# A change to a kernel

A Trainium2 kernel in Tile. Each change is traced through the code before it is run; then its result is given, and at the end why.

## The inputs

From the reference program:

~~~python
D_MODEL = 1024
BATCH = 1
SEQ = 1024
DEPTH = 1
D_MIX = D_MODEL
D_HYENA = D_MIX // 2
D_ATTN = D_MIX - D_HYENA
HEAD_DIM = 64
N_Q_HEADS = D_ATTN // HEAD_DIM
N_KV_HEADS = N_Q_HEADS // 4
GQA_GROUP = N_Q_HEADS // N_KV_HEADS
WINDOW = 128
BLOCK = 128
ROPE_THETA = 10000.0
HYENA_ORDER = 2
SHORT_CONV = 3
FILTER_EMB = 33
FILTER_HIDDEN = 64
N_DIRS = 2
DECAY_TARGET = 1e-2
FAST_DECAY_PCT = 0.3
SLOW_DECAY_PCT = 1.5
EPS = 1e-6
N_HY_PROJ = (HYENA_ORDER + 1) * D_HYENA
D_KV = N_KV_HEADS * HEAD_DIM
D_IN = N_HY_PROJ + D_HYENA + D_ATTN + 2 * D_KV + D_ATTN
kernel_name = "hymba_hyena_swa_hybrid_encoder"
F32 = jnp.float32
_drawn_inputs = setup_inputs
def setup_inputs(seed: int = 0) -> dict:
    key = jax.random.key(seed)
    ks = jax.random.split(key, 24)
    nrm = lambda k, shape, s: jax.random.normal(k, shape, F32) * s
    return {
        'x': nrm(ks[0], (BATCH, SEQ, D_MODEL), 1.0),
        'norm_g': 1.0 + nrm(ks[1], (DEPTH, D_MODEL), 0.02),
        'w_in': nrm(ks[2], (DEPTH, D_MODEL, D_IN), D_MODEL ** -0.5),
        'conv_w': nrm(ks[3], (DEPTH, SHORT_CONV, N_HY_PROJ), SHORT_CONV ** -0.5),
        'conv_b': nrm(ks[4], (DEPTH, N_HY_PROJ), 0.01),
        'filt_w1': nrm(ks[5], (DEPTH, FILTER_EMB, FILTER_HIDDEN), FILTER_EMB ** -0.5),
        'filt_b1': nrm(ks[6], (DEPTH, FILTER_HIDDEN), 0.1),
        'filt_w2': nrm(ks[7], (DEPTH, FILTER_HIDDEN, FILTER_HIDDEN), FILTER_HIDDEN ** -0.5),
        'filt_b2': nrm(ks[8], (DEPTH, FILTER_HIDDEN), 0.1),
        'filt_w3': nrm(ks[9], (DEPTH, FILTER_HIDDEN, FILTER_HIDDEN), FILTER_HIDDEN ** -0.5),
        'filt_b3': nrm(ks[10], (DEPTH, FILTER_HIDDEN), 0.1),
        'filt_w4': nrm(ks[11], (DEPTH, FILTER_HIDDEN, HYENA_ORDER * N_DIRS * D_HYENA), FILTER_HIDDEN ** -0.5),
        'filt_sin_freq': 1.0 + nrm(ks[12], (DEPTH, FILTER_HIDDEN), 0.02),
        'hyena_bias': nrm(ks[13], (DEPTH, HYENA_ORDER, D_HYENA), 1.0),
        'q_norm_g': 1.0 + nrm(ks[14], (DEPTH, HEAD_DIM), 0.02),
        'k_norm_g': 1.0 + nrm(ks[15], (DEPTH, HEAD_DIM), 0.02),
        'attn_sink': nrm(ks[16], (DEPTH, N_Q_HEADS), 0.5),
        'hy_out_norm_g': 1.0 + nrm(ks[17], (DEPTH, D_HYENA), 0.02),
        'attn_out_norm_g': 1.0 + nrm(ks[18], (DEPTH, D_ATTN), 0.02),
        'w_out': nrm(ks[19], (DEPTH, D_MIX, D_MODEL), D_MIX ** -0.5),
    }
def setup_inputs(seed=0):
    import zlib
    import numpy as np
    out = dict(_drawn_inputs(seed))
    spreads = {}
    factors = {'filt_sin_freq': 4.912,
     'q_norm_g': 8.0,
     'k_norm_g': 8.0,
     'attn_sink': 8.0,
     'hy_out_norm_g': 35.867,
     'attn_out_norm_g': 34.316,
     'conv_b': 4.243}
    for name, (base, spread) in spreads.items():
        noise = np.random.default_rng([zlib.crc32(name.encode()), seed]).standard_normal(out[name].shape)
        drawn = base * np.exp(spread * noise) if base else spread * noise
        out[name] = __import__('jax').numpy.asarray(drawn.astype(out[name].dtype))
    for name, factor in factors.items():
        out[name] = (out[name] * factor).astype(out[name].dtype)
    return out
~~~

## The kernel

This version passes the check below.

~~~python
import math
from contextlib import ExitStack
import numpy as np
import concourse.bass as bass
import concourse.tile as tile
from concourse import mybir
F32 = mybir.dt.float32
F32R = mybir.dt.float32r
BF16 = mybir.dt.bfloat16
I32 = mybir.dt.int32
AF = mybir.ActivationFunctionType
ALU = mybir.AluOpType
AX = mybir.AxisListType
PSUM = bass.MemoryType.PSUM
DRAM = bass.MemoryType.DRAM
P = 128
S = 1024
DM = 1024
R8 = 8
CH = 128
NEG = -1.0e30
EPS = 1e-6
NG, NF, NM, NT = 3, 3, 2, 1
PREP, LAG = 1, 10
XL, WR, SHARE0 = 2, 2, 6
SHARE = (1.1, 1.1, 1.1, 1.1)
RT = math.sqrt(0.5)
TWO_PI_A = 6.28125
TWO_PI_B = 2.0 * math.pi - 6.28125
MAGIC = 12582912.0
def view(ap, off, dims):
    return bass.AP(
        tensor=ap.tensor, offset=ap.offset + off, ap=[list(ap.ap[0])] + [list(d) for d in dims]
    )
class Kernel:
    def __init__(self, tc, a, out, dbg=None):
        self.tc, self.nc, self.a, self.out = tc, tc.nc, a, out
        self.dbg = dbg or {}
        self.n = 0
    def dump(self, name, ap):
        if name in self.dbg:
            self.nc.sync.dma_start(self.dbg[name], ap)
    def nm(self, s):
        self.n += 1
        return f"{s}_{self.n}"
    def rsqrt(self, pool, ssq, n, inv_n, steps=None):
        nc = self.nc
        v = pool.tile([P, n], F32, tag=f"rsv{n}", name=self.nm("rsv"))
        vh = pool.tile([P, n], F32, tag=f"rsh{n}", name=self.nm("rsh"))
        t = pool.tile([P, n], F32, tag=f"rst{n}", name=self.nm("rst"))
        y = pool.tile([P, n], F32, tag=f"rsy{n}", name=self.nm("rsy"))
        V = nc.vector
        ops = [
            lambda: V.tensor_scalar(out=v, in0=ssq, scalar1=inv_n, scalar2=EPS, op0=ALU.mult, op1=ALU.add),
            lambda: V.tensor_scalar(
                out=vh, in0=ssq, scalar1=-0.5 * inv_n, scalar2=-0.5 * EPS, op0=ALU.mult, op1=ALU.add
            ),
            lambda: V.tensor_scalar(
                out=y.bitcast(I32), in0=v.bitcast(I32), scalar1=-0.5, scalar2=float(0x5F3759DF),
                op0=ALU.mult, op1=ALU.add,
            ),
        ]
        if n == 1:
            newton = [lambda: V.tensor_scalar(out=t, in0=y, scalar1=y, scalar2=vh, op0=ALU.mult, op1=ALU.mult)]
        else:
            newton = [
                lambda: V.tensor_tensor(out=t, in0=y, in1=y, op=ALU.mult),
                lambda: V.tensor_tensor(out=t, in0=t, in1=vh, op=ALU.mult),
            ]
        newton.append(lambda: V.scalar_tensor_tensor(out=y, in0=t, scalar=1.5, in1=y, op0=ALU.add, op1=ALU.mult))
        ops += 3 * newton
        if steps is None:
            for f in ops:
                f()
        else:
            steps += ops
        return y
    def constants(self, cp):
        nc, a = self.nc, self.a
        self.ident = cp.tile([P, P], F32, name="ident")
        nc.sync.dma_start(self.ident, a["ident"])
        self.identr = cp.tile([P, P], F32R, name="identr")
        nc.scalar.copy(self.identr, self.ident)
        self.identb = cp.tile([P, P], BF16, name="identb")
        nc.scalar.copy(self.identb, self.ident)
        self.conv_w = cp.tile([P, 12, 3], F32, name="conv_w")
        nc.sync.dma_start(self.conv_w, a["conv_w"])
        self.conv_b = cp.tile([P, 12], F32, name="conv_b")
        nc.sync.dma_start(self.conv_b, a["conv_b"])
        self.gn = cp.tile([P, 8], F32, name="gn")
        nc.sync.dma_start(self.gn, a["out_g"])
        self.gx = cp.tile([P, 8], F32, name="gx")
        nc.scalar.dma_start(self.gx, a["norm_g"])
        self.ones = cp.tile([P, P], F32, name="ones")
        nc.vector.memset(self.ones, 1.0)
        self.zssq = cp.tile([P, 4, 8], F32, name="zssq")
    def load_x(self, xp):
        self.xt = []
        for h in range(2):
            xt = xp.tile([P, 8, 512], F32, tag="x", name=self.nm("x"), bufs=2)
            for k in range(0, 8, 2):
                self.nc.sync.dma_start(xt[:, k : k + 2], self.a["x_t"][h][:, k : k + 2])
            self.xt.append(xt)
    def prepare_x(self, h, xp, ps):
        nc = self.nc
        V = nc.vector
        xt = self.xt[h]
        acc = xp.tile([P, 512], F32, tag="xa", name=self.nm("xa"))
        for k in range(8):
            sq = xp.tile([P, 512], F32, tag="xsq", name=self.nm("xsq"), bufs=3)
            if k == 0:
                nc.scalar.activation(acc, xt[:, k], AF.Square)
            else:
                nc.scalar.activation(sq, xt[:, k], AF.Square)
                V.tensor_tensor(out=acc, in0=acc, in1=sq, op=ALU.add)
        pt = ps.tile([P, 4, 2], F32, tag="g", name=self.nm("xss"))
        for t in range(4):
            nc.tensor.matmul(
                pt[:, t, 0:1], acc[:, t * P : (t + 1) * P], self.ones[:, 0:1], start=True, stop=True
            )
        rstd = self.rsqrt(xp, pt[:, :, 0:1].rearrange("p a b -> p (a b)"), 4, 1.0 / DM)
        row = ps.tile([P, 512], F32, tag="g", name=self.nm("xr"))
        for t in range(4):
            dg = xp.tile([P, P], F32, tag="dg", name=self.nm("dg"), bufs=2)
            V.tensor_scalar(out=dg, in0=self.ident, scalar1=rstd[:, t : t + 1], scalar2=None, op0=ALU.mult)
            nc.tensor.matmul(row[:, t * P : (t + 1) * P], self.ones, dg, start=True, stop=True)
        sl = slice(512 * h, 512 * h + 512)
        for k in range(8):
            V.scalar_tensor_tensor(
                out=xt[:, k], in0=xt[:, k], scalar=self.gx[:, k : k + 1], in1=row, op0=ALU.mult, op1=ALU.mult
            )
            hi = self.h_hi[:, k, sl]
            nc.scalar.copy(hi, xt[:, k])
            e = nc.gpsimd if k % XL == XL - 1 else V
            e.tensor_tensor(out=self.h_lo[:, k, sl], in0=xt[:, k], in1=hi.bitcast(F32), op=ALU.subtract)
    def project(self, ct, evac):
        nc = self.nc
        raw = self.wp.tile([P, 8, P], F32, tag="wraw", name=self.nm("wraw"))
        nc.sync.dma_start(raw, self.a["w_in"][ct])
        hi = self.wp.tile([P, 8, P], F32R, tag="whi", name=self.nm("whi"))
        lo = self.wp.tile([P, 8, P], F32R, tag="wlo", name=self.nm("wlo"))
        nc.scalar.copy(hi, raw)
        self.wlo_engine.tensor_tensor(out=lo, in0=raw, in1=hi.bitcast(F32), op=ALU.subtract)
        for h in range(2):
            pt = self.pj.tile([P, 512], F32, tag="proj", name=self.nm("proj"))
            sl = slice(512 * h, 512 * h + 512)
            for k in range(8):
                nc.tensor.matmul(pt, hi[:, k], self.h_hi[:, k, sl], start=k == 0, stop=False)
                nc.tensor.matmul(pt, hi[:, k], self.h_lo[:, k, sl], start=False, stop=False)
                nc.tensor.matmul(pt, lo[:, k], self.h_hi[:, k, sl], start=False, stop=k == 7)
            evac(h, pt)
            yield 5.2
    def hyena_tile(self, n, s, sp, ps):
        nc = self.nc
        ct = 4 * n + s
        raw = sp.tile([P, S], F32, tag="raw", name=self.nm("hraw"))
        sc = sp.tile([P, S], F32, tag="sc", name=self.nm("hsc"))
        def evac(h, pt):
            nc.scalar.copy(raw[:, 512 * h : 512 * h + 512], pt)
        yield from self.project(ct, evac)
        w = self.conv_w
        nc.gpsimd.tensor_scalar(
            out=sc, in0=raw, scalar1=w[:, ct, 1:2], scalar2=self.conv_b[:, ct : ct + 1],
            op0=ALU.mult, op1=ALU.add,
        )
        for o, i, j in ((slice(1, S), slice(0, S - 1), 0), (slice(0, S - 1), slice(1, S), 2)):
            nc.vector.scalar_tensor_tensor(
                out=sc[:, o], in0=raw[:, i], scalar=w[:, ct, j : j + 1], in1=sc[:, o],
                op0=ALU.mult, op1=ALU.add,
            )
        taps = sc.rearrange("p (b a) -> p a b", a=8)
        u = raw.rearrange("p (a c) -> p a c", a=8)
        for h in range(2):
            pt = ps.tile([P, 4, P], F32, tag="g", name=self.nm("uT"))
            for k in range(4):
                t = 4 * h + k
                nc.tensor.transpose(pt[:, k, :], taps[:, t], self.ident)
            nc.scalar.copy(u[:, 4 * h : 4 * h + 4, :], pt)
        nc.sync.dma_start(self.hy[n, s], u)
    def gate_tile(self, c, sp):
        nc = self.nc
        raw = sp.tile([P, S], F32, tag="raw", name=self.nm("graw"))
        def evac(h, pt):
            nc.scalar.activation(raw[:, 512 * h : 512 * h + 512], pt, AF.Silu)
        yield from self.project((12 if c < 4 else 18) + c, evac)
        nc.scalar.mul(raw, raw, self.gn[:, c : c + 1])
        nc.sync.dma_start(self.gt[:, c], raw)
    def rope_table(self, qk, ap):
        nc, a = self.nc, self.a
        gq = ap.tile([P, 2, 64], F32, tag="gq", name=self.nm("gq"), bufs=2)
        nc.scalar.dma_start(gq, a["qk_g"][qk].partition_broadcast(P))
        tab = ap.tile([P, 2, 8, 64], F32, tag="tab", name=self.nm("tab"), bufs=2)
        nc.scalar.dma_start(tab, a["rope"])
        for cs in range(2):
            nc.vector.tensor_tensor(
                out=tab[:, cs], in0=tab[:, cs], in1=view(gq[:, cs], 0, [[0, 8], [1, 64]]), op=ALU.mult
            )
        return tab
    def pair_weights(self, p, ap):
        nc = self.nc
        hi = ap.tile([P, 2, 8, P], F32R, tag="phi", name=self.nm("phi"))
        lo = ap.tile([P, 2, 8, P], F32R, tag="plo", name=self.nm("plo"))
        for c in range(2):
            raw = self.wp.tile([P, 8, P], F32, tag="wraw", name=self.nm("praw"))
            nc.sync.dma_start(raw, self.a["w_in"][16 + 2 * p + c])
            nc.scalar.copy(hi[:, c], raw)
            self.wlo_engine.tensor_tensor(out=lo[:, c], in0=raw, in1=hi[:, c].bitcast(F32), op=ALU.subtract)
        return hi, lo
    def qkv_half(self, p, w, tab, half, sp, ap):
        nc = self.nc
        V = nc.vector
        hi, lo = w
        raw = sp.tile([P, S], F32, tag="raw", name=self.nm("qraw"))
        for n in range(2):
            pt = self.pj.tile([P, 2, 2, P], F32, tag="proj", name=self.nm("qkv"))
            for b in range(2):
                j = 4 * half + 2 * n + b
                tok = slice(j * P, (j + 1) * P)
                for k in range(8):
                    hh, hl = self.h_hi[:, k, tok], self.h_lo[:, k, tok]
                    nc.tensor.matmul(pt[:, b], hh, hi[:, :, k], start=k == 0, stop=False)
                    nc.tensor.matmul(pt[:, b], hh, lo[:, :, k], start=False, stop=False)
                    nc.tensor.matmul(pt[:, b], hl, hi[:, :, k], start=False, stop=k == 7)
            nc.scalar.copy(raw[:, 512 * n : 512 * n + 512], pt.rearrange("p a b c -> p (a b c)"))
            yield 5.2
        nh = 4 if p < 2 else 2
        x = raw.rearrange("p (j h d) -> p j h d", j=4, h=4)[:, :, 0:nh]
        m = sp.tile([P, S], F32, tag="sc", name=self.nm("qm"))
        m = view(m, 0, [[nh * 64, 4], [64, nh], [1, 64]])
        nc.scalar.activation(m, x, AF.Square)
        ssq = ap.tile([P, 4 * nh], F32, tag=f"qssq{nh}", name=self.nm("qssq"))
        V.tensor_reduce(out=ssq, in_=view(m, 0, [[64, 4 * nh], [1, 64]]), axis=AX.X, op=ALU.add)
        r = self.rsqrt(ap, ssq, 4 * nh, 1.0 / 64)
        if p < 2:
            V.tensor_scalar(out=r, in0=r, scalar1=0.125, scalar2=None, op0=ALU.mult)
        V.tensor_tensor(out=x, in0=x, in1=view(r[:], 0, [[nh, 4], [1, nh], [0, 64]]), op=ALU.mult)
        tab = tab[:, :, 4 * half : 4 * half + 4]
        for d in range(2):
            V.tensor_tensor(
                out=m[:, :, :, 32 * d : 32 * d + 32], in0=x[:, :, :, 32 - 32 * d : 64 - 32 * d],
                in1=view(tab[:, 1], 32 * d, [[64, 4], [0, nh], [1, 32]]), op=ALU.mult,
            )
        V.tensor_tensor(out=x, in0=x, in1=view(tab[:, 0], 0, [[64, 4], [0, nh], [1, 64]]), op=ALU.mult)
        V.tensor_tensor(out=x, in0=x, in1=m, op=ALU.add)
        dst = self.qd[4 * half : 4 * half + 4, :, 256 * p : 256 * p + 256].rearrange("j r c -> r j c")
        nc.sync.dma_start(dst, raw.rearrange("p (j c) -> p j c", j=4))
        yield 0.0
    def filter_mlp(self, mp, keep, ps):
        nc, a = self.nc, self.a
        zT = mp.tile([66, 512], F32, name="zT")
        nc.scalar.dma_start(zT, a["zT"])
        w1 = mp.tile([66, P], F32, name="w1")
        w23 = mp.tile([P, 2, P], F32, name="w23")
        nc.vector.memset(w1, 0.0)
        nc.vector.memset(w23, 0.0)
        fb = mp.tile([P, 4], F32, name="fb")
        for h in range(2):
            r = slice(64 * h, 64 * h + 64)
            nc.scalar.dma_start(w1[33 * h : 33 * h + 33, r], a["filt_w1"])
            nc.scalar.dma_start(w23[r, 0, r], a["filt_w2"])
            nc.scalar.dma_start(w23[r, 1, r], a["filt_w3"])
            nc.scalar.dma_start(fb[r, :], a["filt_b"])
        V = nc.vector
        h = None
        for l in range(3):
            pt = ps.tile([P, 512], F32, tag="g", name=self.nm("mlp"))
            if l == 0:
                nc.tensor.matmul(pt, w1, zT, start=True, stop=True)
            else:
                nc.tensor.matmul(pt, w23[:, l - 1, :], h, start=True, stop=True)
            y = mp.tile([P, 512], F32, tag="my", name=self.nm("my"))
            k = mp.tile([P, 512], F32, tag="mk", name=self.nm("mk"))
            V.tensor_scalar(
                out=y, in0=pt, scalar1=fb[:, l : l + 1], scalar2=fb[:, 3:4], op0=ALU.add, op1=ALU.mult
            )
            V.tensor_scalar(
                out=k, in0=y, scalar1=1.0 / (2.0 * math.pi), scalar2=MAGIC, op0=ALU.mult, op1=ALU.add
            )
            V.tensor_scalar(out=k, in0=k, scalar1=-MAGIC, scalar2=None, op0=ALU.add)
            V.scalar_tensor_tensor(out=y, in0=k, scalar=-TWO_PI_A, in1=y, op0=ALU.mult, op1=ALU.add)
            V.scalar_tensor_tensor(out=y, in0=k, scalar=-TWO_PI_B, in1=y, op0=ALU.mult, op1=ALU.add)
            V.tensor_scalar(
                out=y, in0=y, scalar1=3.1415925, scalar2=-3.1415925, op0=ALU.min, op1=ALU.max
            )
            h = mp.tile([P, 512], F32, tag="mh", name=self.nm("mh"), bufs=2)
            nc.scalar.activation(h, y, AF.Sin)
        hh = keep.tile([P, S], F32R, name="hh")
        hl = keep.tile([64, S], F32R, name="hl")
        self.hh, self.hl = hh, hl
        for n in range(2):
            cols, src = slice(512 * n, 512 * n + 512), h[64 * n : 64 * n + 64]
            for k in range(2):
                nc.scalar.copy(hh[64 * k : 64 * k + 64, cols], src)
            own = hh[64 * n : 64 * n + 64, cols]
            V.tensor_tensor(out=hl[:, cols], in0=src, in1=own.bitcast(F32), op=ALU.subtract)
        self.h3 = h
    def filter_weights(self, mp, keep, ps):
        nc, a = self.nc, self.a
        V = nc.vector
        h = self.h3
        w4 = mp.tile([64, 2, 2, 4, CH], F32, name="w4")
        nc.scalar.dma_start(w4, a["filt_w4"].rearrange("h (o d s c) -> h o d s c", o=2, d=2, s=4))
        wd = mp.tile([64, 2, 4, 2, CH], F32, name="wd")
        for o in range(2):
            for d, op in ((0, ALU.add), (1, ALU.subtract)):
                V.tensor_tensor(out=wd[:, o, :, d, :], in0=w4[:, o, 0], in1=w4[:, o, 1], op=op)
        self.wf = keep.tile([P, 2, 4, 2, CH], F32R, name="wf")
        nc.scalar.copy(self.wf[0:64], wd)
        V.tensor_tensor(out=self.wf[64:128], in0=wd, in1=self.wf[0:64].bitcast(F32), op=ALU.subtract)
        self.e0 = keep.tile([33, 512], F32, name="e0")
        hb = mp.tile([1, 2, 512], F32, name="hb")
        nc.scalar.dma_start(hb, a["hyena_bias"])
        for o in range(2):
            pt = ps.tile([1, 512], F32, tag="g", name=self.nm("e0p"))
            nc.tensor.matmul(pt, h[0:64, 0:1], w4[0:64, o, 0].rearrange("p s c -> p (s c)"), start=True, stop=True)
            V.tensor_tensor(out=self.e0[32 * o : 32 * o + 1], in0=pt, in1=hb[:, o], op=ALU.add)
    def filter_spectrum(self, o, s, fp, ps):
        nc = self.nc
        V = nc.vector
        ADD, SUB = ALU.add, ALU.subtract
        dec = fp.tile([P, 8, CH], F32, tag="dec", name=self.nm("dec"), bufs=1)
        nc.sync.dma_start(dec, self.a["decay"][s])
        eo = fp.tile([P, 8, 2, CH], F32, tag="eo", name=self.nm("eo"), bufs=1)
        wf = self.wf[:, o, s].rearrange("p e c -> p (e c)")
        for t in range(0, 8, 2):
            pt = ps.tile([P, 2, 2, CH], F32, tag="f", name=self.nm("gen"))
            for k in range(2):
                pf = pt[:, k].rearrange("p e c -> p (e c)")
                cols = slice((t + k) * P, (t + k + 1) * P)
                nc.tensor.matmul(pf, self.hh[:, cols], wf, start=True, stop=False)
                nc.tensor.matmul(pf, self.hl[:, cols], wf[0:64], start=False, stop=True)
            V.tensor_tensor(
                out=eo[:, t : t + 2], in0=pt, in1=view(dec[:, t], 0, [[CH, 2], [0, 2], [1, CH]]), op=ALU.mult
            )
            yield 1.1
        V.tensor_copy(eo[0:1, 0, 0, :], self.e0[32 * o : 32 * o + 1, s * CH : (s + 1) * CH])
        pos, neg = self.d, self.dn
        def dft(out, terms):
            for n, (m, t, e) in enumerate(terms):
                nc.tensor.matmul(out, m, eo[:, t, e], start=n == 0, stop=n == len(terms) - 1)
        def x_part(out, t):
            if t in (0, 4):
                dft(out[:, 0], [(pos[:, t, 0], t, 0)])
                dft(out[:, 1], [(pos[:, t, 1], t, 1)])
            else:
                dft(out[:, 0], [(pos[:, t, 0], t, 0), (pos[:, 8 - t, 0], 8 - t, 0)])
                dft(out[:, 1], [(pos[:, t, 1], t, 1), (pos[:, 8 - t, 1], 8 - t, 1)])
        def y_part(out, t):
            dft(out[:, 0], [(pos[:, t, 1], t, 0), (neg[:, 2 + t, :], 8 - t, 0)])
            dft(out[:, 1], [(neg[:, t - 1, :], t, 1), (pos[:, 8 - t, 0], 8 - t, 1)])
        def bank(a, b):
            pt = ps.tile([P, 2, 2, CH], F32, tag="f", name=self.nm("dft"))
            for k, (f, t) in enumerate((a, b)):
                f(pt[:, k], t)
            return pt
        def tmp(tag, n=2):
            return fp.tile([P, n, 2, CH], F32, tag=tag, name=self.nm(tag), bufs=1)
        def copied(pt):
            t = fp.tile([P, 2, 2, CH], F32, tag="c0", name=self.nm("fc"), bufs=2)
            nc.scalar.copy(t, pt)
            return t
        def tt(out, x, y, op):
            V.tensor_tensor(out=out, in0=x, in1=y, op=op)
        kt = fp.tile([P, 8, 2, CH], F32, tag="kt", name=self.nm("kt"), bufs=1)
        def two(q, r):
            return view(kt[:], q * 2 * CH, [[(r - q) * 2 * CH, 2], [1, 2 * CH]])
        flat = [[1, 2 * CH]]
        tq = tmp("t")
        x04 = copied(bank((x_part, 0), (x_part, 4)))
        tt(tq[:, 0], x04[:, 0], x04[:, 1], ADD)
        tt(tq[:, 1], x04[:, 0], x04[:, 1], SUB)
        xy2 = bank((x_part, 2), (y_part, 2))
        gh = fp.tile([P, 2, 2, 2, CH], F32, tag="b4", name=self.nm("gh"))
        tt(gh[:, 0], tq, xy2, ADD)
        tt(gh[:, 1], tq, xy2, SUB)
        yield 2.4
        xy1 = copied(bank((x_part, 1), (y_part, 1)))
        xy3 = bank((x_part, 3), (y_part, 3))
        uv = fp.tile([P, 2, 2, 2, CH], F32, tag="b4", name=self.nm("uv"))
        tt(uv[:, 0], xy1, xy3, ADD)
        tt(uv[:, 1], xy1, xy3, SUB)
        yield 1.4
        W = 2 * CH
        g01 = view(gh[:], 0, [[2 * W, 2]] + flat)
        h01 = view(gh[:], W, [[2 * W, 2]] + flat)
        uv0 = view(uv[:], 0, [[3 * W, 2]] + flat)
        tt(two(0, 2), g01, uv0, ADD)
        tt(two(4, 6), g01, uv0, SUB)
        uw = tmp("t")
        tt(uw[:, 0], uv[:, 1, 0], uv[:, 0, 1], ADD)
        tt(uw[:, 1], uv[:, 1, 0], uv[:, 0, 1], SUB)
        uwf = view(uw[:], 0, [[W, 2]] + flat)
        for q, r, c in ((1, 7, RT), (5, 3, -RT)):
            V.scalar_tensor_tensor(out=two(q, r), in0=uwf, scalar=c, in1=h01, op0=ALU.mult, op1=ADD)
        yield 3.2
        return kt
    def butterfly(self, s, d, out, inverse, bp):
        V = self.nc.vector
        ADD, SUB = ALU.add, ALU.subtract
        ef = bp.tile([P, 2, 2, 2, CH], F32, tag="b4", name=self.nm("ef"))
        ml = bp.tile([P, 2, 2, 2, CH], F32, tag="b4", name=self.nm("ml"))
        V.tensor_tensor(out=ef[:, 0], in0=s[:, 0:2], in1=s[:, 2:4], op=ADD)
        V.tensor_tensor(out=ef[:, 1], in0=s[:, 0:2], in1=s[:, 2:4], op=SUB)
        V.tensor_tensor(out=ml[:, 0], in0=d[:, 0:2], in1=d[:, 2:4, ::-1], op=ADD)
        V.tensor_tensor(out=ml[:, 1], in0=d[:, 0:2], in1=d[:, 2:4, ::-1], op=SUB)
        def dst(q0, c0, q1, c1):
            if inverse:
                q0, q1 = (8 - q0) % 8, (8 - q1) % 8
            o0, o1 = (2 * q0 + c0) * CH, (2 * q1 + c1) * CH
            return view(out[:], o0, [[o1 - o0, 2], [1, CH]])
        e0, f0, e1, f1 = ef[:, 0, 0], ef[:, 0, 1], ef[:, 1, 0], ef[:, 1, 1]
        ap_, mp_, am, mm = ml[:, 0, 0], ml[:, 0, 1], ml[:, 1, 0], ml[:, 1, 1]
        V.tensor_tensor(out=dst(0, 0, 0, 1), in0=e0, in1=f0, op=ADD)
        V.tensor_tensor(out=dst(4, 0, 4, 1), in0=e0, in1=f0, op=SUB)
        V.tensor_tensor(out=dst(2, 0, 6, 1), in0=e1, in1=f1[:, ::-1], op=ADD)
        V.tensor_tensor(out=dst(6, 0, 2, 1), in0=e1, in1=f1[:, ::-1], op=SUB)
        gp = bp.tile([P, 2, CH], F32, tag="gp", name=self.nm("gp"), bufs=1)
        gm = bp.tile([P, 2, CH], F32, tag="gm", name=self.nm("gm"), bufs=1)
        V.tensor_tensor(out=gp, in0=mp_, in1=mm[:, ::-1], op=ADD)
        V.tensor_tensor(out=gm, in0=mm, in1=mp_[:, ::-1], op=SUB)
        for o, c, x, y in (
            (dst(1, 0, 7, 1), RT, gp, ap_),
            (dst(5, 0, 3, 1), -RT, gp, ap_),
            (dst(7, 0, 1, 1), RT, gm, am),
            (dst(3, 0, 5, 1), -RT, gm, am),
        ):
            V.scalar_tensor_tensor(out=o, in0=x, scalar=c, in1=y, op0=ALU.mult, op1=ADD)
    def long_conv(self, kt, u, gate, out, bp, ps):
        nc = self.nc
        V = nc.vector
        ADD, SUB, MUL = ALU.add, ALU.subtract, ALU.mult
        def dft(t):
            pt = ps.tile([P, 2, 2, CH], F32, tag="f", name=self.nm("fw"))
            for k in range(2):
                for c in range(2):
                    nc.tensor.matmul(pt[:, k, c], self.d[:, t + k, c], u[:, t + k], start=True, stop=True)
            return pt
        sm = bp.tile([P, 4, 2, CH], F32, tag="b4", name=self.nm("sm"))
        df = bp.tile([P, 4, 2, CH], F32, tag="b4", name=self.nm("df"))
        for t in (0, 2):
            p0 = dft(t)
            c0 = bp.tile([P, 2, 2, CH], F32, tag="c0", name=self.nm("c0"), bufs=2)
            nc.scalar.copy(c0, p0)
            p4 = dft(t + 4)
            V.tensor_tensor(out=sm[:, t : t + 2], in0=c0, in1=p4, op=ADD)
            V.tensor_tensor(out=df[:, t : t + 2], in0=c0, in1=p4, op=SUB)
            yield 1.3
        x = bp.tile([P, 8, 2, CH], F32, tag="x", name=self.nm("X"))
        self.butterfly(sm, df, x, False, bp)
        yield 5.5
        y = bp.tile([P, 8, 2, CH], F32, tag="eo", name=self.nm("Y"), bufs=1)
        def spread(c):
            return view(kt[:], c * CH, [[2 * CH, 8], [0, 2], [1, CH]])
        V.tensor_tensor(out=y, in0=x, in1=spread(1), op=MUL)
        V.tensor_tensor(out=x, in0=x, in1=spread(0), op=MUL)
        yield 4.4
        V.tensor_tensor(out=x[:, :, 0], in0=x[:, :, 0], in1=y[:, :, 1], op=SUB)
        V.tensor_tensor(out=x[:, :, 1], in0=x[:, :, 1], in1=y[:, :, 0], op=ADD)
        sm = bp.tile([P, 4, 2, CH], F32, tag="b4", name=self.nm("ism"))
        df = bp.tile([P, 4, 2, CH], F32, tag="b4", name=self.nm("idf"))
        V.tensor_tensor(out=sm, in0=x[:, 0:4], in1=x[:, 4:8], op=ADD)
        V.tensor_tensor(out=df, in0=x[:, 0:4], in1=x[:, 4:8], op=SUB)
        yield 4.4
        v = bp.tile([P, 8, 2, CH], F32, tag="x", name=self.nm("V"))
        self.butterfly(sm, df, v, True, bp)
        yield 5.5
        for t in (0, 4):
            pt = ps.tile([P, 4, CH], F32, tag="f", name=self.nm("inv"))
            for k in range(4):
                for c in range(2):
                    nc.tensor.matmul(pt[:, k], self.di[:, t + k, c], v[:, t + k, c], start=c == 0, stop=c == 1)
            V.tensor_tensor(out=out[:, t : t + 4], in0=pt, in1=gate[:, t : t + 4], op=MUL)
            yield 0.6
    def hyena_quarter(self, s, bp, ps):
        nc = self.nc
        kt = self.kt
        def rows(tag, bufs):
            return bp.tile([P, 8, CH], F32, tag=tag, name=self.nm(tag), bufs=bufs)
        u, g1, g2 = rows("u", 2), rows("g", 2), rows("g", 2)
        for n, t in enumerate((u, g1, g2)):
            nc.sync.dma_start(t, self.hy[n, s])
        z = rows("u", 2)
        yield from self.long_conv(kt, u, g1, z, bp, ps)
        kt = yield from self.filter_spectrum(1, s, bp, ps)
        z2 = rows("u", 2)
        yield from self.long_conv(kt, z, g2, z2, bp, ps)
        for t in range(8):
            sq = bp.tile([P, 2, CH], F32, tag="gp", name=self.nm("zsq"), bufs=1)[:, 0]
            nc.scalar.activation(sq, z2[:, t], AF.Square, accum_out=self.zssq[:, s, t : t + 1])
        nc.sync.dma_start(self.zd[s], z2)
        if s < 3:
            self.kt = yield from self.filter_spectrum(0, s + 1, bp, ps)
    def attention_setup(self, ap):
        nc, a = self.nc, self.a
        V = nc.vector
        self.mask3 = ap.tile([P, 3, P], F32, name="mask3", bufs=1)
        nc.scalar.dma_start(self.mask3, a["mask_max"])
        mt = ap.tile([P, 3, P], F32, tag="mj", name="mt", bufs=1)
        nc.scalar.dma_start(mt[:, 0:2], a["mask_t"])
        self.mtb = ap.tile([P, 2, P], BF16, name="mtb", bufs=1)
        nc.scalar.copy(self.mtb, mt[:, 0:2])
        self.sink = ap.tile([P, 8], F32, name="sink", bufs=1)
        nc.scalar.dma_start(self.sink, a["attn_sink"].partition_broadcast(P))
        one = ap.tile([P, 2], F32, name="one", bufs=1)
        V.memset(one[:, 0:1], 1.0)
        V.memset(one[:, 1:2], 0.0)
        self.one = one
        self.kt1 = ap.tile([P, 2, S], F32R, name="kt1", bufs=1)
        self.kt2 = ap.tile([66, 2, S], F32R, name="kt2", bufs=1)
        self.vv = ap.tile([P, 8, 2, 66], F32, name="vv", bufs=1)
        nc.scalar.copy(self.vv[:, :, :, 64:66], view(one[:], 0, [[0, 16], [1, 2]]).rearrange("p (a b) c -> p a b c", a=8))
    def block_operands(self, j, ap, ps):
        nc = self.nc
        V = nc.vector
        raw = ap.tile([P, 12, 64], F32, tag="qkv", name=self.nm("qkv"))
        nc.sync.dma_start(raw.rearrange("p h d -> p (h d)"), self.qd[j])
        qq = ap.tile([P, 8, 130], F32R, tag="qq", name=self.nm("qq"), bufs=2)
        nc.scalar.copy(qq[:, :, 64:128], raw[:, 0:8])
        V.tensor_tensor(out=qq[:, :, 0:64], in0=raw[:, 0:8], in1=qq[:, :, 64:128].bitcast(F32), op=ALU.subtract)
        nc.scalar.copy(qq[:, :, 129:130], self.mask3[:, 1, 0:8].rearrange("p (a b) -> p a b", b=1))
        kk = ap.tile([P, 2, 194], F32R, tag="kk", name=self.nm("kk"), bufs=1)
        nc.scalar.copy(
            view(kk[:], 0, [[194, 2], [64, 2], [1, 64]]), view(raw[:, 8:10], 0, [[64, 2], [0, 2], [1, 64]])
        )
        V.tensor_tensor(out=kk[:, :, 128:192], in0=raw[:, 8:10], in1=kk[:, :, 0:64].bitcast(F32), op=ALU.subtract)
        nc.scalar.copy(kk[:, :, 192:194], view(self.one[:], 0, [[0, 2], [1, 2]]))
        nc.scalar.copy(self.vv[:, j, :, 0:64], raw[:, 10:12])
        for lo, n_, dst in ((0, P, self.kt1), (P, 66, self.kt2)):
            pt = ps.tile([P, 2, P], F32R, tag="m", name=self.nm("kT"))
            for g in range(2):
                nc.tensor.transpose(pt[0:n_, g], kk[:, g, lo : lo + n_], self.identr)
            nc.scalar.copy(dst[0:n_, :, j * P : (j + 1) * P], pt[0:n_].bitcast(F32))
        return qq
    def attention_max(self, j, qq, ap, ps):
        nc = self.nc
        V = nc.vector
        k0, k1 = max(j - 1, 0), min(j + 1, 7)
        nk = k1 - k0 + 1
        mask = self.mask3[:, 1 - (j - k0) : 1 - (j - k0) + nk]
        mx = ap.tile([P, 8], F32, tag="mx", name=self.nm("mx"))
        qa, qb = [], []
        for g in range(2):
            pt = ps.tile([P, 4, P], F32R, tag="m", name=self.nm("aT"))
            for h in range(4):
                nc.tensor.transpose(pt[:, h], qq[:, 4 * g + h, 0:128], self.identr)
            at = ap.tile([P, 4, P], F32R, tag="qa", name=self.nm("qa"), bufs=4)
            nc.scalar.copy(at, pt.bitcast(F32))
            qa.append(at)
        for g in range(2):
            for h in range(4):
                pm = ps.tile([P, 3, P], F32, tag="m", name=self.nm("smax"))
                nc.tensor.matmul(
                    pm[:, 0:nk].rearrange("p a b -> p (a b)"), qa[g][:, h],
                    self.kt1[:, g, k0 * P : (k1 + 1) * P], start=True, stop=True,
                )
                junk = ap.tile([P, 3, P], F32, tag="mj", name=self.nm("mj"), bufs=1)
                V.tensor_tensor_reduce(
                    out=junk[:, 0:nk], in0=pm[:, 0:nk], in1=mask, op0=ALU.add, op1=ALU.max,
                    scale=1.0, scalar=NEG, accum_out=mx[:, 4 * g + h : 4 * g + h + 1],
                )
        V.tensor_tensor(out=mx, in0=mx, in1=self.sink, op=ALU.max)
        negm = qq[:, :, 128:129].rearrange("p a b -> p (a b)")
        V.tensor_scalar(out=negm, in0=mx, scalar1=-1.0, scalar2=None, op0=ALU.mult)
        es = ap.tile([P, 8], F32, tag="es", name=self.nm("es"))
        V.tensor_tensor(out=es, in0=self.sink, in1=negm.bitcast(F32), op=ALU.add)
        nc.scalar.activation(es, es, AF.Exp)
        for g in range(2):
            pt = ps.tile([P, 4, P], F32R, tag="m", name=self.nm("bT"))
            for h in range(4):
                nc.tensor.transpose(pt[0:66, h], qq[:, 4 * g + h, 64:130], self.identr)
            bt = ap.tile([66, 4, P], F32R, tag="qb", name=self.nm("qb"), bufs=4)
            nc.scalar.copy(bt, pt[0:66].bitcast(F32))
            qb.append(bt)
        o = ap.tile([P, 8, 64], F32, tag="ao", name=self.nm("ao"), bufs=3)
        return j, k0, nk, qa, qb, es, o
    def attention_scores(self, blk, g, hp, ap, ps):
        nc = self.nc
        j, k0, nk, qa, qb, es, o = blk
        st = ps.tile([P, 4, 2 * P], F32, tag="st", name=self.nm("st"))
        av = qa[g][:, 2 * hp : 2 * hp + 2].rearrange("p a b -> p (a b)")
        bv = qb[g][:, 2 * hp : 2 * hp + 2].rearrange("p a b -> p (a b)")
        for n in range(nk):
            kb = k0 + n
            edge = 0 if kb < j else (1 if kb > j else None)
            keys = slice(kb * P, (kb + 1) * P)
            nc.tensor.matmul(st[:, n], self.kt1[:, g, keys], av, start=True, stop=False)
            nc.tensor.matmul(st[:, n], self.kt2[:, g, keys], bv, start=False, stop=edge is None)
            if edge is not None:
                nc.tensor.matmul(
                    st[:, n].rearrange("p (a b) -> p a b", a=2), self.identb,
                    view(self.mtb[:, edge], 0, [[0, 2], [1, P]]), start=False, stop=True,
                )
        pf = ap.tile([P, 3, 2 * P], F32, tag="pf", name=self.nm("pf"), bufs=3)
        nc.scalar.activation(pf[:, 0:nk], st[:, 0:nk], AF.Exp)
        return pf
    def attention_values(self, blk, g, hp, probs, ap, ps):
        nc = self.nc
        V = nc.vector
        j, k0, nk, qa, qb, es, o = blk
        pv = ps.tile([P, 2, 66], F32, tag="pv", name=self.nm("pv"))
        for h in range(2):
            for n in range(nk):
                cols = slice(h * P, (h + 1) * P)
                nc.tensor.matmul(pv[:, h], probs[:, n, cols], self.vv[:, k0 + n, g], start=n == 0, stop=n == nk - 1)
        h0 = 4 * g + 2 * hp
        den = ap.tile([P, 2], F32, tag="den", name=self.nm("den"))
        V.tensor_tensor(out=den, in0=pv[:, :, 64:65].rearrange("p a b -> p (a b)"), in1=es[:, h0 : h0 + 2], op=ALU.add)
        V.reciprocal(den, den)
        V.tensor_tensor(
            out=o[:, h0 : h0 + 2], in0=pv[:, :, 0:64], in1=view(den[:], 0, [[1, 2], [0, 64]]), op=ALU.mult
        )
    def attention_norm(self, blk, ap):
        nc = self.nc
        of = blk[-1].rearrange("p h d -> p (h d)")
        sq = ap.tile([P, 512], F32, tag="mj", name=self.nm("osq"), bufs=1)
        ssq = ap.tile([P, 1], F32, tag="ossq", name=self.nm("ossq"))
        nc.scalar.activation(sq, of, AF.Square, accum_out=ssq)
        rstd = self.rsqrt(ap, ssq, 1, 1.0 / 512)
        nc.scalar.mul(of, of, rstd[:, 0:1])
        nc.sync.dma_start(self.od[blk[0]], of)
    def output_weights(self, c, op, sp):
        nc = self.nc
        raw = sp.tile([P, DM], F32, tag="wraw", name=self.nm("woraw"))
        nc.sync.dma_start(raw, self.a["w_out"][c * P : (c + 1) * P])
        nc.scalar.copy(self.woh[:, c], raw)
        nc.gpsimd.tensor_tensor(out=self.wol[:, c], in0=raw, in1=self.woh[:, c].bitcast(F32), op=ALU.subtract)
    def hyena_output(self, c, rstd, sp, ps):
        nc = self.nc
        V = nc.vector
        g = sp.tile([P, S], F32, tag="gate", name=self.nm("gate"))
        nc.sync.dma_start(g, self.gt[:, c])
        y = sp.tile([P, 8, P], F32, tag="y", name=self.nm("y"))
        nc.sync.dma_start(y, self.zd[c])
        for t in range(8):
            nc.scalar.mul(y[:, t], y[:, t], rstd[:, t : t + 1])
        for h in range(2):
            pt = ps.tile([P, 4, P], F32, tag="t", name=self.nm("yT"))
            for k in range(4):
                nc.tensor.transpose(pt[:, k], y[:, 4 * h + k], self.ident)
            gv = g.rearrange("p (b a) -> p a b", a=8)[:, 4 * h : 4 * h + 4]
            V.tensor_tensor(out=gv, in0=pt, in1=gv, op=ALU.mult)
        nc.scalar.copy(self.yh[:, c], g)
        V.tensor_tensor(out=self.yl[:, c], in0=g, in1=self.yh[:, c].bitcast(F32), op=ALU.subtract)
    def output_operands(self, j, op, ps):
        nc, a = self.nc, self.a
        V = nc.vector
        rows = slice(j * P, (j + 1) * P)
        xt = op.tile([P, DM], F32, tag="xr", name=self.nm("xr"))
        nc.sync.dma_start(xt, a["x"][rows])
        g = op.tile([P, 4, P], F32, tag="ga", name=self.nm("ga"))
        nc.sync.dma_start(g, self.gt[:, 4:8, rows])
        of = op.tile([P, 512], F32, tag="of", name=self.nm("of"))
        nc.sync.dma_start(of, self.od[j])
        pt = ps.tile([P, 4, P], F32, tag="t", name=self.nm("oT"))
        for c in range(4):
            nc.tensor.transpose(pt[:, c], of[:, c * P : (c + 1) * P], self.ident)
        V.tensor_tensor(out=g, in0=pt, in1=g, op=ALU.mult)
        ah = op.tile([P, 4, P], F32R, tag="ah", name=self.nm("ah"))
        al = op.tile([P, 4, P], F32R, tag="al", name=self.nm("al"))
        nc.scalar.copy(ah, g)
        V.tensor_tensor(out=al, in0=g, in1=ah.bitcast(F32), op=ALU.subtract)
        return j, xt, ah, al
    def output_part(self, blk, n, c0, po):
        nc = self.nc
        j, xt, ah, al = blk
        rows = slice(j * P, (j + 1) * P)
        cols = slice(512 * n, 512 * n + 512)
        for c in range(c0, c0 + 4):
            yh, yl = (self.yh[:, c, rows], self.yl[:, c, rows]) if c < 4 else (ah[:, c - 4], al[:, c - 4])
            nc.tensor.matmul(po, yh, self.woh[:, c, cols], start=c == 0, stop=False)
            nc.tensor.matmul(po, yh, self.wol[:, c, cols], start=False, stop=False)
            nc.tensor.matmul(po, yl, self.woh[:, c, cols], start=False, stop=c == 7)
        if c0 == 4:
            nc.vector.tensor_tensor(out=xt[:, cols], in0=po, in1=xt[:, cols], op=ALU.add)
            nc.sync.dma_start(self.out[rows, cols], xt[:, cols])
    def run(self):
        tc, nc, a = self.tc, self.nc, self.a
        with ExitStack() as top:
            def pool(stack, name, bufs, **kw):
                return stack.enter_context(tc.tile_pool(name=name, bufs=bufs, reuse_waits="tile", **kw))
            def banks(stack, name, side="left", **tags):
                p = tc.tile_pool(name=name, bufs=1, space=PSUM, reuse_waits="tile", side=side)
                return Banks(stack.enter_context(p), tags)
            dp = top.enter_context(tc.tile_pool(name="scratch", bufs=1, space=DRAM))
            self.gt = dp.tile([P, 8, S], F32, name="gt")
            self.qd = dp.tile([8, P, 768], F32, name="qd")
            self.zd = [dp.tile([P, 8, CH], F32, name=f"zd{s}") for s in range(4)]
            self.hy = {
                (n, s): dp.tile([P, 8, CH], F32, name=f"hy{n}{s}") for n in range(3) for s in range(4)
            }
            self.od = [dp.tile([P, 512], F32, name=f"od{j}") for j in range(8)]
            cp = pool(top, "const", 1)
            self.constants(cp)
            left, right, psum = ExitStack(), ExitStack(), ExitStack()
            hp = pool(left, "hT", 1)
            self.h_hi = hp.tile([P, 8, S], F32R, name="h_hi")
            self.h_lo = hp.tile([P, 8, S], F32R, name="h_lo")
            sp = Defaults(pool(left, "stage", 1), raw=2, sc=1)
            self.wp = Defaults(pool(left, "w", 2), whi=2, wlo=2, wraw=WR)
            self.wlo_engine = nc.gpsimd
            self.pj = pool(psum, "pj", 2, space=PSUM)
            psr = ExitStack()
            pg = banks(psum, "psG", g=NG)
            pf = banks(psr, "psF", side="right", f=NF)
            ps = Both(pg, pf)
            keep = pool(right, "mlpk", 1, side="right")
            qs = ExitStack()
            qp = pool(qs, "qkv", 1)
            def run_all(*gens):
                for g in gens:
                    for _ in g:
                        pass
            def chain(*gens):
                for g in gens:
                    yield from g
            def weave(a, b, share, whole=True):
                ta = tb = 0.0
                while a is not None or b is not None:
                    if a is None and not whole:
                        return
                    if b is None or (a is not None and ta * share <= tb):
                        try:
                            ta += next(a)
                        except StopIteration:
                            a = None
                    else:
                        try:
                            tb += next(b)
                        except StopIteration:
                            b = None
            H = [[self.hyena_tile(n, s, sp, ps) for n in range(3)] for s in range(4)]
            G = [self.gate_tile(c, sp) for c in range(8)]
            with ExitStack() as px:
                mp = pool(px, "mlp", 1, side="right")
                with ExitStack() as py:
                    xp = pool(py, "x", 1, side="right")
                    self.load_x(xp)
                    self.prepare_x(0, xp, ps)
                    w = self.pair_weights(2, qp)
                    tab_k = self.rope_table(1, qp)
                    self.prepare_x(1, xp, ps)
                    self.filter_mlp(mp, keep, ps)
                self.filter_weights(pool(px, "w4", 1, side="right"), keep, ps)
            tab_q = self.rope_table(0, qp)
            dpool = pool(right, "dft", 1, side="right")
            self.d = dpool.tile([P, 8, 2, P], F32, name="d")
            self.dn = dpool.tile([P, 6, P], F32, name="dn")
            self.di = dpool.tile([P, 8, 2, P], F32, name="di")
            nc.scalar.dma_start(self.d, a["dft"])
            nc.scalar.dma_start(self.dn, a["dft_neg"])
            nc.scalar.dma_start(self.di, a["dft_inv"])
            cpool = Defaults(pool(right, "spectrum", 1, side="right"), b4=4)
            def first():
                yield from chain(*(self.qkv_half(2, w, tab_k, h, sp, qp) for h in range(2)))
                yield from H[0][0]
                for p in range(2):
                    v = self.pair_weights(p, qp)
                    yield from chain(*(self.qkv_half(p, v, tab_q, h, sp, qp) for h in range(2)))
                    yield from H[0][1 + p]
            def spectrum():
                self.kt = yield from self.filter_spectrum(0, 0, cpool, ps)
            weave(spectrum(), first(), SHARE0)
            qs.close()
            bp = Split(cpool, Defaults(pool(right, "conv", 1, side="right"), x=1), ("x", "u", "g", "gp", "gm"))
            fill = [H[1] + G[0:3], H[2] + G[3:6], H[3] + G[6:8]]
            for s in range(3):
                weave(self.hyena_quarter(s, bp, ps), chain(*fill[s]), SHARE[s])
            left.close()
            psum.close()
            ap = pool(top, "attn", 2)
            pa = banks(top, "psA", st=1, m=NM, pv=1)
            def attention():
                self.attention_setup(ap)
                qq = {j: self.block_operands(j, ap, pa) for j in range(2)}
                yield 1.0
                blk = {0: self.attention_max(0, qq.pop(0), ap, pa)}
                yield 1.0
                units = [(j, g, hp) for j in range(8) for g in range(2) for hp in range(2)]
                probs = {0: self.attention_scores(blk[0], 0, 0, ap, pa)}
                for n, (j, g, hp) in enumerate(units):
                    k = n % 4
                    if k == 0 and j < 6:
                        qq[j + 2] = self.block_operands(j + 2, ap, pa)
                    if n + 1 < len(units):
                        nj, ng, nhp = units[n + 1]
                        probs[n + 1] = self.attention_scores(blk[nj], ng, nhp, ap, pa)
                    if k == 1 and j < 7:
                        blk[j + 1] = self.attention_max(j + 1, qq.pop(j + 1), ap, pa)
                    self.attention_values(blk[j], g, hp, probs.pop(n), ap, pa)
                    if k == 1 and j > 0:
                        self.attention_norm(blk.pop(j - 1), ap)
                    yield 3.0
                self.attention_norm(blk.pop(7), ap)
                yield 0.0
            att = attention()
            weave(self.hyena_quarter(3, bp, ps), att, SHARE[3], whole=False)
            right.close()
            psr.close()
            ps = banks(top, "psB", side="right", o=2, t=NT)
            op = pool(top, "out", 1, side="right")
            self.woh = op.tile([P, 8, DM], F32R, name="woh")
            self.wol = op.tile([P, 8, DM], F32R, name="wol")
            self.yh = op.tile([P, 4, S], F32R, name="yh")
            self.yl = op.tile([P, 4, S], F32R, name="yl")
            bp = pool(top, "blockO", 2, side="right")
            xp = pool(top, "hy_out", 1, side="right")
            def preparation():
                ztot = xp.tile([P, 8], F32, name="ztot")
                nc.vector.tensor_reduce(
                    out=ztot, in_=self.zssq.rearrange("p s t -> p t s"), axis=AX.X, op=ALU.add
                )
                rstd = self.rsqrt(xp, ztot, 8, 1.0 / 512)
                for c in range(8):
                    self.output_weights(c, op, xp)
                    if c < 4:
                        self.hyena_output(c, rstd, xp, ps)
                    yield
            def output_block(j):
                ready = self.output_operands(j, bp, ps)
                yield
                po = [ps.tile([P, 512], F32, tag="o", name=self.nm("po")) for _ in range(2)]
                for k in range(4):
                    self.output_part(ready, k % 2, 4 * (k // 2), po[k % 2])
                    yield
            def outputs():
                nxt = output_block(0)
                next(nxt)
                for j in range(8):
                    cur = nxt
                    for k in range(4):
                        if k == 3 and j < 7:
                            nxt = output_block(j + 1)
                            next(nxt)
                        next(cur)
                        yield
            prep, outs = preparation(), outputs()
            n = 0
            for _ in att:
                for _ in range(PREP):
                    next(prep, None)
                if n >= LAG:
                    next(outs)
                n += 1
            for _ in outs:
                pass
class Defaults:
    def __init__(self, pool, **tags):
        self.pool, self.tags = pool, tags
    def tile(self, shape, dtype, tag, name, bufs=None):
        return self.pool.tile(shape, dtype, tag=tag, name=name, bufs=self.tags.get(tag, bufs or 1))
class Split:
    def __init__(self, first, second, tags):
        self.pools, self.tags = (first, second), tags
    def tile(self, shape, dtype, tag, name, bufs=None):
        return self.pools[tag in self.tags].tile(shape, dtype, tag=tag, name=name, bufs=bufs)
class Both:
    def __init__(self, *pools):
        self.of = {t: p for p in pools for t in p.tags}
    def tile(self, shape, dtype, tag, name):
        return self.of[tag].tile(shape, dtype, tag, name)
class Banks:
    def __init__(self, pool, tags):
        self.pool, self.tags = pool, tags
    def tile(self, shape, dtype, tag, name, bufs=None):
        return self.pool.tile(shape, dtype, tag=tag, name=name, bufs=self.tags[tag])
def shape_constants():
    f32 = np.float32
    i = np.arange(P)
    c = {"ident": np.eye(P, dtype=f32)}
    ang = 2.0 * np.pi * np.outer(8 * i[:, None] + np.arange(8), i + 0.5).reshape(P, 8, P) / 2048.0
    d = np.stack([np.cos(ang), -np.sin(ang)], axis=2)
    c["dft"] = d.astype(f32)
    c["dft_neg"] = np.concatenate([-d[:, 1:4, 0], -d[:, 5:8, 1][:, ::-1]], axis=1).astype(f32)
    c["dft_inv"] = (d / 1024.0).transpose(3, 1, 2, 0).astype(f32)
    tok = (8 * i[None, :] + np.arange(8)[:, None]).reshape(-1)
    t = np.linspace(0.0, 1.0, S, dtype=f32)
    f = np.linspace(1e-4, 15, 16, dtype=f32)
    w = (2.0 * math.pi * np.arange(S, dtype=f32) / S).astype(f32)
    fw = (f[None, :] * w[:, None]).astype(f32)
    z = np.concatenate([t[:, None], np.cos(fw), -np.sin(fw)], axis=1).astype(f32)[tok]
    c["zT"] = np.concatenate([z[:512].T, z[512:].T], axis=0)
    deltas = np.linspace(math.log(1e-2) / 1.5, math.log(1e-2) / 0.3, 512, dtype=f32)
    decay = np.exp(-t[:, None] * np.abs(deltas)[None, :]).astype(f32)
    c["decay"] = decay.reshape(P, 8, 4, CH).transpose(2, 0, 1, 3)
    pos = (128 * np.arange(8)[None, :] + i[:, None]).astype(f32)
    inv = (10000.0 ** (-np.arange(32, dtype=f32) / 32)).astype(f32)
    an = (pos[:, :, None] * inv).astype(f32)
    co, si = np.cos(an), np.sin(an)
    c["rope"] = np.stack([np.concatenate([co, co], -1), np.concatenate([-si, si], -1)], axis=1).astype(f32)
    left = np.where(i[:, None] <= i[None, :], 0.0, NEG).astype(f32)
    right = np.where(i[None, :] <= i[:, None], 0.0, NEG).astype(f32)
    c["mask_max"] = np.stack([left, np.zeros_like(left), right], axis=1)
    c["mask_t"] = np.stack([left.T, right.T], axis=1)
    return c
def laid_out(x):
    f = {}
    f["x"] = x["x"][0]
    f["x_t"] = x["x"][0].reshape(2, 512, 8, P).transpose(0, 3, 2, 1)
    f["norm_g"] = x["norm_g"][0].reshape(8, P).T
    f["w_in"] = x["w_in"][0].reshape(8, P, 26, P).transpose(2, 1, 0, 3)
    f["conv_w"] = x["conv_w"][0].reshape(3, 12, P).transpose(2, 1, 0)
    f["conv_b"] = x["conv_b"][0].reshape(12, P).T
    f["out_g"] = np.concatenate([x["hy_out_norm_g"][0], x["attn_out_norm_g"][0]]).reshape(8, P).T
    f["filt_w1"] = x["filt_w1"][0]
    f["filt_w2"] = x["filt_w2"][0]
    f["filt_w3"] = x["filt_w3"][0]
    f["filt_w4"] = x["filt_w4"][0]
    f["filt_b"] = np.stack([x["filt_b1"][0], x["filt_b2"][0], x["filt_b3"][0], x["filt_sin_freq"][0]], axis=1)
    f["hyena_bias"] = x["hyena_bias"]
    q, k = x["q_norm_g"][0], x["k_norm_g"][0]
    f["qk_g"] = np.stack([np.stack([g, np.concatenate([g[32:], g[:32]])]) for g in (q, k)])
    f["attn_sink"] = x["attn_sink"][0]
    f["w_out"] = x["w_out"][0]
    f.update(shape_constants())
    return {n: np.ascontiguousarray(v) for n, v in f.items()}
def kernel(**inputs):
    import concourse.bacc as bacc
    from concourse.bass_utils import run_bass_kernel_spmd
    arrays = laid_out({n: np.asarray(v) for n, v in inputs.items()})
    nc = bacc.Bacc("TRN2", target_bir_lowering=False, num_devices=1)
    aps, given = {}, {}
    for n, v in arrays.items():
        aps[n] = nc.dram_tensor(f"in_{n}", v.shape, mybir.dt.from_np(v.dtype), kind="ExternalInput").ap()
        given[f"in_{n}"] = v
    out = nc.dram_tensor("out_x", (S, DM), F32, kind="ExternalOutput").ap()
    with tile.TileContext(nc) as tc:
        Kernel(tc, aps, out).run()
    r = run_bass_kernel_spmd(nc, [given], core_ids=[0])
    return r.results[0]["out_x"].reshape(1, S, DM)
~~~

## The check

Each version is built for the chip and then run in the instruction-level simulator with its race detector on. The run must end, and the outputs must be finite and agree with the reference within bounds. A version can fail by a data race, a semaphore race, a deadlock, NaN or inf, wrong values, a read of memory that it has not written, or a refusal by the build. The simulator fills memory that was never written with NaN and refuses most reads of bytes that still belong to an earlier tile. Tile gives a tile its slot at its first write; tiles of one tag take their slots in the order in which the code first writes them, while other ready work may be reordered; a deadlock over slots is found when the kernel is built.

## Change 1, to the kernel above

~~~diff
--- before.py
+++ after.py
@@ -21,9 +21,10 @@
 NEG = -1.0e30
 EPS = 1e-6
 NG, NF, NM, NT = 3, 3, 2, 1
-PREP, LAG = 1, 10
+LAG = 6
 XL, WR, SHARE0 = 2, 2, 6
-SHARE = (1.1, 1.1, 1.1, 1.1)
+LEAD = 5
+SHARE = (1.1, 1.1, 1.1, 0.15)
 RT = math.sqrt(0.5)
 TWO_PI_A = 6.28125
 TWO_PI_B = 2.0 * math.pi - 6.28125
@@ -718,7 +719,7 @@
                 while a is not None or b is not None:
                     if a is None and not whole:
                         return
-                    if b is None or (a is not None and ta * share <= tb):
+                    if b is None or (a is not None and ta * share <= tb + LEAD):
                         try:
                             ta += next(a)
                         except StopIteration:
@@ -836,13 +837,11 @@
             prep, outs = preparation(), outputs()
             n = 0
             for _ in att:
-                for _ in range(PREP):
-                    next(prep, None)
-                if n >= LAG:
+                next(prep, None)
+                if n >= LAG and next(prep, 1) == 1:
                     next(outs)
                 n += 1
-            for _ in outs:
-                pass
+            run_all(prep, outs)
 class Defaults:
     def __init__(self, pool, **tags):
         self.pool, self.tags = pool, tags
~~~

### Trace

1. Hunks in order.
 - Constants: `PREP` goes, `LAG` 10 becomes 6, `LEAD = 5` is new, and `SHARE[3]` goes from 1.1 to 0.15. No shape, tag or bank count is touched.
 - `weave`: the test that picks generator `a` becomes `ta * share <= tb + LEAD`. It changes the program order of the hyena, spectrum, projection and attention work in every weave.
 - Tail: one `next(prep, None)` per trip. When `n >= LAG` a second `next(prep, 1)` follows, and `next(outs)` runs only if it returned 1. `run_all(prep, outs)` replaces the draining loop. It touches the order of writes to `woh`, `wol`, `yh`, `yl` and `od[j]` against their reads.

2. Names. `PREP` was read only in the removed loop. `LEAD` is a module global read in `weave`. `run_all` is a local function of `run`, defined before use with `*gens`. An already exhausted `prep` passes through its `for` with no trips.

3. First weave, `spectrum()` against `first()`, share 6. At the start 0 <= 5, so `a` yields 1.1. Then 6.6 > 5, so `b` yields 5.2, and so on. Could the new order let one side read what the other has not written? `filter_spectrum(0, 0)` reads `hh`, `hl`, `wf`, `e0`, `d` and `dn`, all written earlier in `run`. `first()` uses `h_hi`, `h_lo` and the pair weights. The first weave runs with `whole=True`, so `self.kt` and `hy[n, 0]` are both written before `hyena_quarter(0)` is created.

4. Weaves for s = 0, 1, 2. `a` reads `self.hy[n, s]`, written by `H[s]` one weave earlier. `b` writes `hy[n, s+1]` and `gt`. `self.kt` is read when `hyena_quarter` first runs, after the preceding weave has drained. Tags: `a` takes "f" banks and the `cpool`/conv tags; `b` takes "g", "proj", "raw", "sc" and "wraw/whi/wlo". No tag is shared, so the order of first writes inside each tag is the same as in the old interleaving, and no new slot cycle can come from mixing them.

5. Last weave, share 0.15, `whole=False`. The hyena yields of `long_conv` sum to 1.3·2 + 5.5 + 4.4 + 4.4 + 5.5 + 0.6·2 = 23.6. The spectrum gives 4·1.1 + 2.4 + 1.4 + 3.2 = 11.4, and a second conv 23.6, total 58.6. Attention advances when 0.15·ta > tb + 5.
 - ta = 35.0: 5.25 > 5, first attention yield, tb = 1.
 - ta = 43.1: 6.465 > 6, second yield, tb = 2.
 - ta = 47.5: 7.125 > 7, third yield (unit 0), tb = 5.
 - ta = 58.6: 8.79 < 10, none.

 `a` then ends and the weave returns. Attention has used 3 of its 1 + 1 + 32 + 1 = 35 yields, so 32 trips remain. Trip n completes unit n + 1 for n = 0..30; trip 31 is the yield after `attention_norm(blk.pop(7), ap)`.

6. Are quarter 3's results complete before the tail? `if a is None and not whole: return` is reached only after StopIteration, so `zssq[:, 3, :]` and `zd[3]` have been issued. `ztot` reads `zssq` over s = 0..3 and t = 0..7, all written by `accum_out`.

7. Is `prep` drained before the outputs read its tiles? It yields None 8 times. Trips 0..5 take yields 1..6. Trip 6 takes the seventh, then `next(prep, 1)` takes the eighth and returns None. `None == 1` is False, so no output work is emitted. Trip 7: the first call returns the default, the second returns 1, and `next(outs)` runs. By then `output_weights` was called for c = 0..7 and `hyena_output` for c = 0..3, so every slice of `woh`, `wol`, `yh` and `yl` that `output_part` reads has a writer ahead of it.

8. Does `output_block` read `od[j]` before `attention_norm` writes it? The norm of block j is emitted in unit 4(j+1)+1, for j < 7.
 - `od[0]`: norm in unit 5; read in trip 7, after unit 8. Closed.
 - `od[j+1]`: read at output step i = 4j+3, trip n = 4j+10, after unit 4j+11; its norm was in unit 4j+9. The slack is two units.
 - Middle, `od[3]` (j = 2): trip 18, after unit 19; norm in unit 17.
 - `od[6]` (j = 5): trip 30, after unit 31; norm in unit 29.
 - `od[7]`: i = 27 would fall in trip 34, which does not exist. It is read in `run_all`, after trip 31 has emitted `attention_norm(blk.pop(7), ap)`.

 This is where a much larger share of early output steps would break; the numbers hold.

9. Can `next(outs)` raise StopIteration? Trips 7..31 use 25 of its 32 yields. The remaining 7 run in `run_all`.

10. PSUM banks. During the last weave: "st" is 4 × 256 fp32 = 4096 B, 2 banks; "m" 2; "pv" 1; "f" 3; total 8. After `psr.close()`: 5 + "o" 2 + "t" 1 = 8. Counts are unaltered by the diff. More attention work now runs beside psB, but in banks of its own.

11. Slots of the tail. "t" has one slot: each `hyena_output` half and each `output_operands` writes it, then VectorE consumes it before the next tile's first write in program order. Two back-to-back `prep` steps in trip 6 (c = 6, 7) skip `hyena_output` and cycle "wraw" only, each tile read by ScalarE and GpSimd before the next load. "o" has two slots: block j's second pair of parts, k = 2 and 3, is emitted before block j+1 resumes past its first yield and asks for `po`. "xr", "ga" and "ah" have two slots for the two live blocks.

12. SBUF. The pools opened and closed, and their order around `right.close()`, are as before; only how far attention has come at that point differs. Its tiles live in `ap` on the left, so closing the right stack leaves them intact. New right-side tiles take old conv bytes, whose readers and writers were all issued, and Tile orders the reuse.

13. Engine hazards. No instruction is added, so no operand or dtype rule is newly met. The Trainium skill's page "DMA: Bandwidth & Descriptors" warns that a DMA which reads what an earlier DMA wrote needs a wait on completion. The `od[j]` store and load are such a pair; Tile derives that wait because the store comes first in program order (step 8). The order inside each PSUM accumulation group is also kept: `output_part` with c0 = 0 precedes c0 = 4 for each `po`, although two groups alternate, and those occupy different banks.

14. Weighing. No fault was found. The riskiest new access is the load of `self.od[j]` with the outputs starting at trip 7. It is closed by `if k == 1 and j > 0: self.attention_norm(blk.pop(j - 1), ap)`, emitted two units ahead. Next is the read of `woh`/`yh`, closed by `next(prep, 1) == 1`. What remains is a slot cycle visible only to the scheduler, and the printed order gives none. The forecast is a pass.

Verdict before the run: it passes the check (chance of passing: 93 in 100).

### Result

The version passed the check.

## Why change 1 passed

A near version produced NaN or inf:

~~~text
NonfiniteError: od1_76 has 65536 nan elements, 100%
~~~

From that version to this one:

~~~diff
--- before.py
+++ after.py
@@ -24,5 +24,5 @@
 LAG = 6
 XL, WR, SHARE0 = 2, 2, 6
-LEAD = 15
+LEAD = 5
 SHARE = (1.1, 1.1, 1.1, 0.15)
 RT = math.sqrt(0.5)
~~~

The place nearest to breaking is the load `nc.sync.dma_start(of, self.od[j])`. It must come in program order after `nc.sync.dma_start(self.od[blk[0]], of)` in `attention_norm`. Nothing in `outputs()` tests for this; only the counts of yields keep it.

With `LEAD = 5` the last weave gives attention three yields, at ta = 35.0, 43.1 and 47.5, so tail trip n ends with unit n + 1. `next(prep, 1) == 1` holds the outputs back until trip 7. The load of `od[j+1]` falls in trip 4j + 10, after unit 4j + 11; its store is in unit 4j + 9.

With `LEAD = 15`, 0.15 · 58.6 = 8.79 never exceeds 15, so attention starts only in the tail and trip n ends with unit n − 2. The load of `od[0]` in trip 7 still follows unit 5, which stores it. The load of `od[1]` in trip 10 follows unit 8, but its store is in unit 9. The message names `od1_76`, all 65536 elements (128 × 512) NaN: the whole tile was read before any write. The order of the two lines comes from the code, and the NaN fill from the check's stated rule.

On a chip. No chip run of this version is shown, and a pass in the simulator leaves that open.

The trace in hindsight. The forecast was right. Step 8 decided it, resting on the three attention yields counted in step 5. Recounted: units 8, 11, 19 and 31 against stores in units 5, 9, 17 and 29, and `od[7]` loaded in `run_all` after the last norm. The result settles step 14's open doubt about a slot cycle, as far as the build goes, and the near run confirms that the `od[j]` load was the right access to name. The trace did not state how few attention yields would still suffice: one is enough, and none fails by one unit, at `od[1]`.

To carry over. When a change alters how far one generator runs before another starts, and a DRAM tile passes between them, count the yields left and check for each block that the storing step is issued before the loading one.
